# A change to a kernel

A Trainium2 kernel in raw Bass. Each change is traced through the code before it is run; then its result is given, and at the end why.

## The inputs

From the reference program:

~~~python
D_MODEL = 1024
BATCH = 1
SEQ = 256
DEPTH = 1
HEAD_DIM = 64
NSA_HEADS = 8
NSA_KV_GROUPS = 2
NSA_HPG = NSA_HEADS // NSA_KV_GROUPS
NSA_WIDTH = NSA_HEADS * HEAD_DIM
NSA_KV_COLS = NSA_KV_GROUPS * HEAD_DIM
FOX_HEADS = 8
FOX_WIDTH = FOX_HEADS * HEAD_DIM
CMP_BLOCK = 32
CMP_STRIDE = 16
CMP_HIDDEN = 256
SEL_BLOCK = 64
SEL_TOPN = 16
SEL_Q_BLOCK = 32
WINDOW = 512
Q_BLOCK = 128
N_EXPERTS = 32
TOP_K = 4
D_FF = D_MODEL
SWIGLU_LIMIT = 7.0
SWIGLU_ALPHA = 1.702
RMS_EPS = 1e-6
NEG_INF = -1e30
FORCED_SCORE = 1e9
S1 = NSA_WIDTH
S2 = S1 + 6 * NSA_KV_COLS
S3 = S2 + 3 * NSA_HEADS
S4 = S3 + 3 * FOX_WIDTH
S5 = S4 + FOX_HEADS
D_IN = S5 + 2 * D_MODEL
kernel_name = 'hybrid_nsa_fox_moe_block'
~~~

The reference program's inputs, by name, type and shape:

~~~text
x: float32 [1, 256, 1024]
g_attn: float32 [1, 1024]
w_in: float32 [1, 1024, 4896]
qn_nsa: float32 [1, 64]
kn_cmp: float32 [1, 64]
kn_sel: float32 [1, 64]
kn_win: float32 [1, 64]
pos_cmp_k: float32 [1, 32, 64]
w_ck1: float32 [1, 2048, 256]
b_ck1: float32 [1, 256]
w_ck2: float32 [1, 256, 64]
b_ck2: float32 [1, 64]
pos_cmp_v: float32 [1, 32, 64]
w_cv1: float32 [1, 2048, 256]
b_cv1: float32 [1, 256]
w_cv2: float32 [1, 256, 64]
b_cv2: float32 [1, 64]
b_nsa_gate: float32 [1, 24]
qn_fox: float32 [1, 64]
kn_fox: float32 [1, 64]
b_forget: float32 [1, 8]
w_up_nsa: float32 [1, 512, 1024]
w_up_fox: float32 [1, 512, 1024]
b_merge: float32 [1, 2048]
w_out: float32 [1, 1024, 1024]
g_mlp: float32 [1, 1024]
w_router: float32 [1, 1024, 32]
b_router: float32 [1, 32]
w_e_gate: float32 [1, 32, 1024, 1024]
b_e_gate: float32 [1, 32, 1024]
w_e_up: float32 [1, 32, 1024, 1024]
b_e_up: float32 [1, 32, 1024]
w_e_down: float32 [1, 32, 1024, 1024]
b_e_down: float32 [1, 32, 1024]
~~~

## The kernel

This version passes the check below. Parts that the changes do not touch are left out, as marked.

~~~python
from contextlib import ExitStack
import concourse.bass as bass
from concourse import mybir
ALU = mybir.AluOpType
ACT = mybir.ActivationFunctionType
F32 = mybir.dt.float32
F32R = mybir.dt.float32r
I32 = mybir.dt.int32
AX = mybir.AxisListType
P = 128
T = 256
NT = T // P
D = 1024
KD = D // P
# ... lines 15 to 21 left out
E = 32
C = 64
ROUNDS = T // C
TOPK = 4
EPS = 1e-6
# ... lines 27 to 32 left out
IN_HEADS = EX_SLOTS
STEPS = 4
# ... lines 35 to 38 left out
R_GA, R_GM, R_PK, R_PV, R_BK1, R_BV1, R_BM = 0, 8, 16, 32, 48, 50, 52
R_QN, R_KC, R_KS, R_KW, R_QF, R_KF, R_ALL = 68, 69, 70, 71, 72, 73, 74
B_GATE, B_CK2, B_CV2, B_ROUTER, B_ALL = 0, 32, 96, 160, 192
def build(nc, a, out):
    with ExitStack() as ctx:
        def sb(name, shape, dt=F32):
            return ctx.enter_context(nc.sbuf_tensor(name, shape, dt))
        def sem(name):
            return ctx.enter_context(nc.semaphore(name))
        banks = [ctx.enter_context(nc.psum_tensor(f"bank{i}", [P, 512], F32)) for i in range(4)]
        bank45 = ctx.enter_context(nc.psum_tensor("bank45", [P, 2, 512], F32))
        bank67 = ctx.enter_context(nc.psum_tensor("bank67", [P, 2, 512], F32))
        PJ = [banks[0], banks[1]]
        S = [banks[2], banks[3]]
        TB = [bank45[:, 0, :], bank45[:, 1, :]]
        OB = [bank67[:, 0, :], bank67[:, 1, :]]
# ... lines 55 to 64 left out
        with ExitStack() as parts:
            oT_lo = parts.enter_context(nc.sbuf_tensor("oT_lo", [P, 4, 2, T], F32R))
        OT_PLACE = (0, 3, 1, 2)
        heads = sb("heads", [P, 7168])
# ... lines 69 to 74 left out
        w_c2 = sb("w_c2", [P, 2, 2, DH])
        w_r = sb("w_r", [P, KD, E])
        ident = sb("ident", [P, P])
        causal = sb("causal", [P, T])
        before = sb("before", [P, P])
        upto = sb("upto", [P, P])
        ones = sb("ones", [P, P])
        spread = sb("spread", [NC, P])
        own_head = sb("own_head", [P, HN])
        cmask = sb("cmask", [P, NT, NC])
        cneg = sb("cneg", [P, NT, NC])
        slot_no = sb("slot_no", [P, C])
        t_pos = sb("t_pos", [P, NT])
        small = sb("small", [P, 760])
        route = sb("route", [P, (ROUNDS * E + 2 * STEPS) * 4])
        in_tile = sb("in_tile", [P, NT * E])
# ... lines 91 to 96 stand in the diff
        def tok(off, n):
            return rows[:, off:off + NT * n * DE].rearrange("p (t h d) -> p t h d", t=NT, h=n)
        o = 0
        q_tok = tok(o, HN); o += NT * HN * DE
        ks_tok = tok(o, G); o += NT * G * DE
# ... lines 102 to 114 left out
        def feat(off, n):
            return heads[0:DE, off:off + n * T].rearrange("p (h t) -> p h t", t=T)
        qT, ksT, kwT = feat(0, HN), feat(2048, G), feat(2560, G)
        fqT, fkT = feat(3072, HF), feat(5120, HF)
        yT = heads[:, 4096:6144].rearrange("p (k t) -> p k t", t=T)
        yT_hi, yT_lo = hT_hi, hT_lo
        def hb(off, n=512):
            return heads[:, off:off + n]
        hflat_x = hT[:, :, :].rearrange("p k t -> p (k t)")
        ex_lead = [hflat_x[:, 512 * i:512 * i + 512].rearrange("p (k s) -> p k s", s=2 * C) for i in range(2)]
        ex_tail = hflat_x[:, 1024:1536].rearrange("p (k s) -> p k s", s=2 * C)
# ... lines 126 to 134 stand in the diff
        pr = [work[:, 768 + 384 * i:1152 + 384 * i] for i in range(2)]
        prT = [work[:, 1536 + 384 * i:1920 + 384 * i] for i in range(2)]
        cur = [0]
        def sm_(n, shape=None, **kw):
            v = small[:, cur[0]:cur[0] + n]
# ... lines 140 to 142 left out
        ss = sm_(2); rr = sm_(2); minus_half = sm_(8)
# ... lines 144 to 152 left out
        above = sm_(64, "p (t e) -> p t e", t=NT)
        tot = sm_(8)
# ... lines 155 to 168 left out
        count = work[:, 320:384].rearrange("p (t e) -> p t e", t=NT)
        chosen = work[:, 384:448].rearrange("p (t e) -> p t e", t=NT)
        comb = work[:, 448:512].rearrange("p (t e) -> p t e", t=NT)
        hot = work[:, 1536:1792].rearrange("p (t u s) -> p t u s", t=NT, u=2)
# ... lines 173 to 179 stand in the diff
            "vec_in", "small_in", "ebias_in", "bdown_in", "out_sent"))
        ring_in = [sem(f"ring_in{i}") for i in range(EX_SLOTS)] + [sem("in_heads")]
        vrow_set, pool_step, consts_made = map(sem, ("vrow_set", "pool_step", "consts_made"))
        mean_made, inv_made = sem("mean_made"), sem("inv_made")
        v_step, a_step, v_loop_step = sem("vector_step"), sem("scalar_step"), sem("vector_loop_step")
        vec_turned, vec_kept = sem("vec_turned"), sem("vec_kept")
        xn_made, xn_turned, hT_made = sem("xn_made"), sem("xn_turned"), sem("hT_made")
        hT_hi_made, hT_lo_made = sem("hT_hi_made"), sem("hT_lo_made")
        hi_made, chunk_used = sem("hi_made"), sem("chunk_used")
        lo_made, lo_made_v = sem("low_made_by_gpsimd"), sem("low_made_by_vector")
        proj_done, proj_read_a, proj_read_v = sem("proj_done"), sem("proj_read_a"), sem("proj_read_v")
        gates_kept, gates_tanh, f_abs, f_exp, f_ln, f_neg = map(sem, (
            "gates_kept", "gates_tanh", "f_abs", "f_exp", "f_ln", "f_neg"))
        f_summed, f_placed = sem("f_summed"), sem("f_placed")
        kv_turned, blk_made, hid_done, hid_in, hid_tanh, hid_made, hid_rows, hid_turned = map(sem, (
            "kv_turned", "blk_made", "hid_done", "hid_in", "hid_tanh", "hid_made", "hid_rows", "hid_turned"))
        ck_done, ck_kept, ck_turned, ck_ready = map(sem, ("ck_done", "ck_kept", "ck_turned", "ck_ready"))
        turned, kept_a, kept_v = sem("turned"), sem("kept_a"), sem("kept_v")
        cs_done, cs_max, cs_exp, cp_made, cp_turned, cpT_made, co_done, co_kept = map(sem, (
            "cs_done", "cs_max", "cs_exp", "cp_made", "cp_turned", "cpT_made", "co_done", "co_kept"))
        s_done, s_max, p_made, p_turned, pT_made, o_done, o_kept = map(sem, (
            "s_done", "s_max", "p_made", "p_turned", "pT_made", "o_done", "o_kept"))
        merge_done, merge_made = sem("merge_done"), sem("merge_made")
        o_turned, oT_hi_made, oT_lo_made, up_done, y_made, yT_hi_made, yT_lo_made, out_used, out_done = map(sem, (
            "o_turned", "oT_hi_made", "oT_lo_made", "up_done", "y_made", "yT_hi_made", "yT_lo_made", "out_used",
            "out_done"))
        squared, xn_ready, summed, lg_moved, lg_exp, comb_made = map(sem, ("squared", "xn_ready", "summed", "lg_moved", "lg_exp", "comb_made"))
        lg_done, sel_made, pos_done, route_made, comb_turned, combT_made, bd_done, bd_added = map(sem, (
# ... lines 208 to 213 stand in the diff
        g_made, sig_made, up_read, eh_made, eh_turned, ehT_made = map(sem, (
            "g_made", "sig_made", "up_read", "eh_made", "eh_turned", "ehT_made"))
        y_kept, spread_done, added, rows_added = map(sem, (
            "y_kept", "spread_done", "added", "rows_added"))
# ... lines 218 to 223 left out
        MERGE_AT = {m: i for i, m in enumerate(m for m in range(24) if m % 3 != 2)}
        INVERTED = [rr[:, 0:1], rr[:, 1:2]] + [rrq[:, 0:G]] * 4 + [rrq] * 5 + [ck_r[0:NC, :], rrq] \
            + [rr[:, 0:1], rr[:, 1:2]]
        N_INV = len(INVERTED)
        CHAIN = 2
        block = ctx.enter_context(nc.Block())
# ... lines 230 to 248 left out
        slot_of = {name: RING[i % len(RING)] for i, name in enumerate(in_ring)}
        slot_of["cv1"] = IN_HEADS
        view, arrives, n_in = {}, {}, [0] * (EX_SLOTS + 1)
        for name, pieces, k, n in BLOCKS:
            s = slot_of[name]
            place = heads if s == IN_HEADS else ring[:, s, :]
            view[name] = place[:, 0:k * n].rearrange("p (k n) -> p k n", k=k)
            n_in[s] += 16 * len(pieces)
            arrives[name] = (s, n_in[s])
# ... lines 258 to 270 stand in the diff
        def split_piece(j):
            if j < MERGE:
                name, k = SPLIT[j // KD], j % KD
                n = view[name].shape[2]
# ... lines 275 to 279 left out
            if j < OUT:
                c = j - UP
                return [(view[name][:, :, P * c:P * c + P], (slice(4 * m, 4 * m + 4), q))
                        for m, name in enumerate(("up_nsa", "up_fox"))], ["up_nsa", "up_fox"]
            kk = j - OUT
            name = f"out{kk // 4}"
            return [(view[name][:, kk % 4, :].rearrange("p (a b) -> p a b", b=P), (slice(0, KD), q))], [name]
        def keep_low(eng, vec, j, made):
            eng.wait_ge(hi_made, j + 1)
            for w, (k, n) in split_piece(j)[0]:
                last = vec.tensor_tensor(w_lo[:, k, n], w, w_hi[:, k, n], ALU.subtract)
            last.then_inc(made, 1)
# ... lines 292 to 296 left out
        def ex_place(m, h, u, first=False):
            if first:
                return HEAD.index((m, h))
            i = [(bm, bh) for bm, bh, _ in BODY].index((m, h))
            return len(BODY) * (u + BODY[i][2]) - 2 + i
# ... lines 302 to 306 left out
        def _(sp):
            for t in range(NT):
                sp.dma_start(x[:, t, :], a["x"][0, P * t:P * t + P, :]).then_inc(x_in[t], 16)
            def load(name, pieces):
                for src, c0, w in pieces:
                    sp.dma_start(view[name][:, :, c0:c0 + w], src).then_inc(ring_in[slot_of[name]], 16)
            load("kv", BLOCKS[0][1][:1])
            sp.wait_ge(vrow_set, 1)
            for r0, nr, name in ((R_GA, 8, "g_attn"), (R_GM, 8, "g_mlp"), (R_BK1, 2, "b_ck1"), (R_BV1, 2, "b_cv1"),
                                 (R_BM, 16, "b_merge")):
                sp.dma_start(vrow[r0:r0 + nr, :], a[name][0].rearrange("(r n) -> r n", r=nr)).then_inc(vec_in, 16)
            load("kv", BLOCKS[0][1][1:])
            for r0, name in ((R_QN, "qn_nsa"), (R_KC, "kn_cmp"), (R_KS, "kn_sel"), (R_KW, "kn_win"),
                             (R_QF, "qn_fox"), (R_KF, "kn_fox")):
                sp.dma_start(vrow[r0:r0 + 1, 0:DH], a[name]).then_inc(vec_in, 16)
            sp.dma_start(gain_m[:, :].rearrange("p (h k) -> p h k", h=2),
                         a["g_mlp"][0].rearrange("(h p k) -> p h k", h=2, p=P)).then_inc(gain_in, 16)
            for r0, name in ((R_PK, "pos_cmp_k"), (R_PV, "pos_cmp_v")):
                sp.dma_start(vrow[r0:r0 + 16, :], a[name][0].rearrange("(r u) d -> r (u d)", u=2)).then_inc(vec_in, 16)
            def load_half(m, h, e, place):
                src = a[ex_src[m]][0, bass.ds(e, 1)] if not isinstance(e, int) else a[ex_src[m]][0, e:e + 1]
                src = src.rearrange("o (h p k) n -> h p (o k n)", h=2, p=P)
                s = EX_ORDER[place % EX_SLOTS]
                sp.dma_start(ring[:, s, :], src[h]).then_inc(ring_in[s], 16)
# ... lines 331 to 337 stand in the diff
                if isinstance(it, int):
                    e, e_before, now, prev = it, it - 1, it, it - 1
                else:
                    e = sp.snap(sp.to_reg(it & (E - 1)), min_val=0, max_val=E - 1)
                    e_before = sp.snap(sp.to_reg((it - 1) & (E - 1)), min_val=0, max_val=E - 1)
                    now, prev = sp.to_reg(it), sp.to_reg(it - 1)
                freed_by = [(half_done["up"], prev), (mat_done["up"], prev), (half_done["gate"], now),
                            (half_done["down"], prev), (mat_done["down"], prev), (mat_done["gate"], now)]
                for i, (m, h, back) in enumerate(BODY):
# ... lines 347 to 353 stand in the diff
                        sp.wait_ge(*freed_by[i])
                    load_half(m, h, e_before if back else e, place)
            for i, (name, pieces, k, n) in enumerate(BLOCKS):
                if name == "out1":
                    expert_head(0, 1)
                if name == "cv1":
                    sp.wait_ge(squared, NT)
                elif in_ring.index(name) >= len(RING):
                    for user in freed[in_ring[in_ring.index(name) - len(RING)]]:
# ... lines 363 to 368 stand in the diff
            with sp.Fori(STEPS, E, STEPS) as base:
                for u in range(STEPS):
                    expert_body(base, u)
            sp.wait_ge(route_made, 1)
            total = sp.value_load(total_i[0:1, 0:1], min_val=E, max_val=ROUNDS * E)
            last_step = sp.value_load(total_i[0:1, 1:2], min_val=E - 1, max_val=ROUNDS * E - 1)
            with sp.If(total > E):
                with sp.Fori(E, total, STEPS) as base:
                    for u in range(STEPS):
                        expert_body(base, u)
            sp.wait_ge(mat_done["up"], last_step)
            load_half("down", 0, E - 1, ex_place("down", 0, STEPS - 1))
            sp.wait_ge(half_done["gate"], total)
            load_half("down", 1, E - 1, ex_place("down", 1, STEPS - 1))
            for t in range(NT):
                if t == 0:
                    sp.wait_ge(added, total + total)
                else:
                    sp.wait_ge(rows_added, total + total)
                sp.dma_start(out[0, P * t:P * t + P, :], x[:, t, :]).then_inc(out_sent, 16)
            sp.wait_ge(out_sent, 32)
        @block.gpsimd
        def _(pool):
            n = [0]
            def step(ins):
                n[0] += 1
                ins.then_inc(pool_step, 1)
                pool.wait_ge(pool_step, n[0])
# ... lines 397 to 447 left out
            def invert():
                r = INVERTED[turn[0]]
                turn[0] += 1
                pool.wait_ge(mean_made, turn[0])
                nc.gpsimd.tensor_tensor(r, r, minus_half[0:r.shape[0], 0:r.shape[1]], ALU.pow).then_inc(inv_made, 1)
            for t in range(NT):
                invert()
            for j in range(0, N_SPLIT, 2):
                b, k = j // KD, j % KD
                if b >= 1 and k == 0:
                    invert()
                if b == 5 and k == 0:
                    invert()
                keep_low(pool, nc.gpsimd, j, lo_made)
# ... lines 462 to 468 stand in the diff
        def _(act):
            n = [0]
            def step(ins):
                n[0] += 1
                ins.then_inc(a_step, 1)
                act.wait_ge(a_step, n[0])
# ... lines 475 to 480 left out
            def square_out(t):
                return heads[:, 2048 + D * t:2048 + D * t + D]
            def square_rows(t):
                nc.scalar.activation(square_out(t), x[:, t, :],
                                     ACT.Square, accum_out=ss[:, t:t + 1]).then_inc(squared, 1)
# ... lines 486 to 488 left out
            def keep_high(j):
                parts, names = split_piece(j)
# ... lines 491 to 495 left out
            def keep_high_tile(t):
                for j in range(2):
                    act.wait_ge(hT_made, 2 * t + j + 1)
                    k, q = slice(4 * j, 4 * j + 4), slice(P * t, P * t + P)
                    nc.scalar.activation(hT_hi[:, k, q], hT[:, k, q], ACT.Copy).then_inc(hT_hi_made, 1)
# ... lines 501 to 508 left out
            for i in range(12):
# ... lines 510 to 521 left out
                if b == 0:
                    if t == 0:
                        act.wait_ge(xn_turned, 4)
# ... lines 525 to 529 left out
                elif b == 1:
                    nc.scalar.activation(vw[:, t], ps[:, 128:256].rearrange("p (g d) -> p g d", g=G), ACT.Copy)
                    nc.scalar.activation(gates[:, t], ps[:, 256:288], ACT.Copy).then_inc(gates_kept, 1)
                    nc.scalar.activation(sq[i % 2][:, 0:P], ps[:, 0:128], ACT.Square).then_inc(proj_read_a, 1)
                    if t == 1:
# ... lines 535 to 540 left out
                        nc.scalar.activation(fa[:, :, :], fb[:, :, :], ACT.Ln, bias=1.0).then_inc(f_ln, 1)
                elif b == 5:
                    nc.scalar.activation(fv[:, t], ps[:, :].rearrange("p (h d) -> p h d", h=HF), ACT.Copy).then_inc(proj_read_a, 1)
# ... lines 544 to 558 left out
            for m in range(24):
# ... lines 560 to 566 left out
                if m in MERGE_AT:
                    c = MERGE_AT[m]
                    act.wait_ge(merge_done, c + 1)
                    nc.scalar.activation(mergeT[:, c, :], PJ[c % 2][:, 0:T], ACT.Tanh, scale=0.5,
                                         bias=scaled[:, c:c + 1]).then_inc(merge_made, 1)
                    keep_high(MERGE + c + 3)
            for mix in range(2):
                for j in range(2):
                    act.wait_ge(o_turned, 2 * mix + j + 1)
                    nc.scalar.activation(oT_hi[:, OT_PLACE[2 * mix + j]], (S, TB)[mix][j][:, :].rearrange("p (k t) -> p k t", k=2),
                                         ACT.Copy).then_inc(oT_hi_made, 1)
# ... lines 578 to 580 left out
            for c in range(KD):
                if c:
                    act.wait_ge(up_done, c)
                keep_high(UP + c + 3)
                act.wait_ge(y_made, c + 1)
                nc.scalar.activation(yT_hi[:, c, :], yT[:, c, :], ACT.Copy).then_inc(yT_hi_made, 1)
# ... lines 587 to 603 stand in the diff
                last = nc.scalar.activation(xn[:, t, :].rearrange("q (h k p) -> q h p k", h=2, p=P),
                                            x[:, t, :].rearrange("q (h p k) -> q h p k", h=2, p=P),
                                            ACT.Copy, scale=rr[:, t:t + 1])
            last.then_inc(xn_ready, 1)
            act.wait_ge(lg_moved, 1)
            nc.scalar.activation(lg[:, :, :], lg[:, :, :], ACT.Exp).then_inc(lg_exp, 1)
            def keep_hot(done):
                act.wait_ge(hotw_turned, done)
                nc.scalar.activation(hotT, bank45[:, 1, 0:T].rearrange("p (t q) -> p t q", t=NT), ACT.Copy).then_inc(hotT_made, 1)
            def keep_y(done):
                act.wait_ge(mat_done["down"], done)
                nc.scalar.activation(e_y, banks[3][:, :], ACT.Copy).then_inc(y_kept, 1)
# ... lines 616 to 622 left out
            act.wait_ge(route_made, 1)
            total = act.value_load(total_i[0:1, 0:1], min_val=E, max_val=ROUNDS * E)
# ... lines 625 to 632 left out
        def _(dve):
            n = [0]
            def step(ins):
                n[0] += 1
                ins.then_inc(v_step, 1)
                dve.wait_ge(v_step, n[0])
            n_inv = [0]
            def inv_rms(dst, src, width):
                nc.vector.tensor_scalar(dst, src, 1.0 / width, EPS, ALU.mult, ALU.add).then_inc(mean_made, 1)
                n_inv[0] += 1
                dve.wait_ge(inv_made, n_inv[0])
            def norm_row_tile(t, made):
                inv_rms(rr[:, t:t + 1], ss[:, t:t + 1], D)
                nc.vector.tensor_scalar(xn[:, t, :], x[:, t, :], rr[:, t:t + 1], None, ALU.mult).then_inc(made, 1)
            def keep_hT_tile(gain_col, bank_list, base, t):
                for j in range(2):
                    dve.wait_ge(xn_turned, base + 2 * t + j + 1)
                    nc.vector.tensor_tensor(hT[:, 4 * j:4 * j + 4, P * t:P * t + P],
                                            bank_list[2 * t + j][:, :].rearrange("p (k q) -> p k q", k=4),
                                            col(vcol[:, gain_col + 4 * j:gain_col + 4 * j + 4], P), ALU.mult).then_inc(hT_made, 1)
            for t in range(NT):
                dve.wait_ge(squared, t + 1)
# ... lines 655 to 662 left out
            def keep_low_tile(t):
                q = slice(P * t, P * t + P)
                dve.wait_ge(hT_made, 2 * t + 2)
# ... lines 666 to 715 left out
            nc.vector.tensor_copy(hid_a, S[0][:, 0:P]).then_inc(hid_rows, 1)
# ... lines 717 to 732 left out
            nc.vector.scalar_tensor_tensor(out=hflat, in0=hid_b, scalar=1.0, in1=hid_a, op0=ALU.add, op1=ALU.mult).then_inc(hid_made, 1)
            dve.wait_ge(f_summed, 1)
            nc.vector.tensor_copy(b_router, OB[0][:, 32:64])
            nc.vector.tensor_copy(fk_tok[:, :, :, DH], OB[0][:, 0:16].rearrange("p (t h) -> p t h", t=NT)).then_inc(f_placed, 1)
            for t in range(NT):
                head_norm(8 + t, 0, HF, fq_tok[:, t, :, 0:DH])
                if t == 0:
# ... lines 740 to 746 left out
                    nc.vector.tensor_copy(vc16, S[1][0:NC, P:2 * P]).then_inc(ck_kept, 1)
# ... lines 748 to 788 left out
            nc.vector.tensor_copy(cpT, S[1][:, 0:T].rearrange("p (t q) -> p t q", t=NT)).then_inc(cpT_made, 1)
            dve.wait_ge(co_done, 1)
            nc.vector.tensor_copy(o_nsa[:, 0, :], OB[0])
            nc.vector.tensor_copy(o_nsa[:, 1, :], OB[1]).then_inc(co_kept, 1)
# ... lines 793 to 802 left out
            def keep_pT(m):
                dve.wait_ge(p_turned, m + 1)
                nc.vector.tensor_copy(prT[m % 2], TB[m % 2][:, 0:384]).then_inc(pT_made, 1)
# ... lines 806 to 822 left out
            def keep_low_o(mix):
                for j in range(2):
                    dve.wait_ge(o_turned, 2 * mix + j + 1)
# ... lines 826 to 843 left out
            for c in range(KD):
                dve.wait_ge(up_done, c + 1)
                ps = PJ[c % 2]
                step(nc.vector.scalar_tensor_tensor(out=yT[:, c, :], in0=mergeT[:, c, :], scalar=1.0, in1=ps[:, 0:T],
                                                    op0=ALU.add, op1=ALU.mult))
                step(nc.vector.scalar_tensor_tensor(out=tmp_up, in0=mergeT[:, KD + c, :], scalar=1.0, in1=ps[:, T:2 * T],
                                                    op0=ALU.add, op1=ALU.mult))
                nc.vector.tensor_tensor(yT[:, c, :], yT[:, c, :], tmp_up, ALU.add).then_inc(y_made, 1)
                dve.wait_ge(y_made, c + 1)
# ... lines 853 to 858 stand in the diff
            step(nc.vector.tensor_scalar(less_hi[:, :], less_hi[:, :], -1.0, None, ALU.mult))
            for e in range(2):
# ... lines 861 to 879 stand in the diff
                                                      in1=b_router, op0=ALU.mult, op1=ALU.add)
            step(last)
            for t in range(NT):
                last = nc.vector.max(top8[:, t, :], logits[:, t, :])
            step(last)
            fourth = top8[:, :, TOPK - 1:TOPK].to_broadcast([P, NT, E])
            nc.vector.tensor_tensor(equal, logits, fourth, ALU.is_equal)
            step(nc.vector.tensor_tensor(above[:, :, :], logits, fourth, ALU.is_gt))
            nc.vector.tensor_tensor(lg[:, :, :], logits, top8[:, :, 0:1].to_broadcast([P, NT, E]), ALU.subtract).then_inc(lg_moved, 1)
            step(nc.vector.tensor_reduce(tot[:, 0:2], above[:, :, :], AX.X, ALU.add))
            nc.vector.tensor_scalar(tot[:, 2:4], tot[:, 0:2], -1.0, float(TOPK), ALU.mult, ALU.add)
            step(nc.vector.tensor_tensor_scan(work[:, 320:384], in_tile[:, :], work[:, 256:320], 0.0, ALU.mult, ALU.add))
            step(nc.vector.tensor_tensor(count, count, col(tot[:, 2:4], E), ALU.is_le))
            step(nc.vector.tensor_tensor(count, count, equal, ALU.mult))
            nc.vector.tensor_tensor(chosen, above[:, :, :], count, ALU.add).then_inc(sel_made, 1)
            dve.wait_ge(sel_made, 1)
            dve.wait_ge(lg_exp, 1)
            step(nc.vector.tensor_tensor(comb, lg[:, :, :], chosen, ALU.mult))
            step(nc.vector.tensor_reduce(tot[:, 4:6], comb, AX.X, ALU.add))
            step(nc.vector.reciprocal(tot[:, 6:8], tot[:, 4:6]))
# ... lines 900 to 922 stand in the diff
                step(nc.vector.scalar_tensor_tensor(out=tot[:, 1:2], in0=tot[:, 0:1], scalar=float(C * r), in1=tot[:, 1:2],
                                                    op0=ALU.is_gt, op1=ALU.add))
            step(nc.vector.tensor_scalar(tot[:, 2:3], tot[:, 1:2], float(E), float(E), ALU.mult, ALU.add))
            step(nc.vector.tensor_scalar(tot[:, 3:4], tot[:, 2:3], -1.0, None, ALU.add))
            nc.vector.tensor_copy(total_i[:, :], tot[0:1, 2:4]).then_inc(route_made, 1)
            def expert(it, u, first):
# ... lines 929 to 933 left out
                rv = route[:, :].rearrange("p (s j) -> p s j", j=4)
# ... lines 935 to 939 left out
                if u % 2 == 0:
                    for t in range(NT):
# ... lines 942 to 944 left out
                        last.then_inc(hot_made, 1)
# ... lines 946 to 968 left out
            def keep_hT(done):
                dve.wait_ge(eh_turned, done)
                nc.vector.tensor_copy(e_hT, bank45[:, 0, :].rearrange("p (k h s) -> p k h s", h=2, s=C)).then_inc(ehT_made, 1)
            def next_sel(it, u):
# ... lines 973 to 975 left out
                nc.vector.tensor_copy(e_sel[:, (u + 1) % 2, :].rearrange("p (h s) -> p h s", h=2),
                                      sel.to_broadcast([P, 2, C])).then_inc(sel_ready, 1)
            def keep_x(i, u):
# ... lines 979 to 983 left out
                nc.vector.tensor_tensor(dst, banks[0][:, :].rearrange("p (k s) -> p k s", s=2 * C),
                                        col(gain_m[:, c:c + 4], 2 * C), ALU.mult).then_inc(ex_made, 1)
            def add_biases():
                for t in range(NT):
                    dve.wait_ge(bd_done, t + 1)
                    for h in range(2):
                        last = nc.vector.tensor_tensor(x[:, t, 512 * h:512 * h + 512], x[:, t, 512 * h:512 * h + 512],
                                                       bank67[:, h, :], ALU.add)
                    last.then_inc(bd_added, 1)
            def add_rows(i):
                for j in range(4):
                    t, h = j // 2, j % 2
                    dve.wait_ge(spread_done, i * 4 + j + 1)
# ... lines 997 to 1009 stand in the diff
                for u in range(STEPS):
                    expert(base + u, u, False)
            keep_hT(total)
            add_rows(dve.value_load(total_i[0:1, 1:2], min_val=E - 1, max_val=ROUNDS * E - 1))
        @block.tensor
        def _(pe):
            mm = nc.tensor.matmul
            def turn_rows(src, t, bank_list):
                for j in range(2):
                    for k in range(4):
                        c = P * (4 * j + k)
                        last = nc.tensor.transpose(bank_list[2 * t + j][:, P * k:P * k + P], src[:, t, c:c + P], ident[:, :])
                    last.then_inc(xn_turned, 1)
            pe.wait_ge(consts_made, 1)
            pe.wait_ge(vec_in, 16 * 13)
            nc.tensor.transpose(TB[0][:, 0:R_ALL], vrow[:, :], ident[0:R_ALL, 0:R_ALL]).then_inc(vec_turned, 1)
# ... lines 1026 to 1029 left out
            def project(i, name, n):
# ... lines 1031 to 1037 left out
                if t == 0:
# ... lines 1039 to 1042 left out
                    for k in range(KD):
                        pe.wait_ge((lo_made, lo_made_v)[k % 2], KD // 2 * b + k // 2 + 1)
# ... lines 1045 to 1082 left out
            nc.tensor.transpose(S[0][:, P:2 * P], hid_a, ident[:, :]).then_inc(hid_turned, 1)
# ... lines 1084 to 1088 left out
            mm(OB[0][:, 8:16], upto[:, :], fb[:, 1, :], start=False, stop=True).then_inc(f_summed, 1)
# ... lines 1090 to 1104 left out
            mm(S[1][:, 0:P], spread[:, :], vc16, start=True, stop=True).then_inc(ck_turned, 1)
# ... lines 1106 to 1140 left out
            def scores(m):
# ... lines 1142 to 1145 left out
                mm(S[m % 2][:, P:384], q[:, h, P:T], k[:, g, :], start=True, stop=True).then_inc(s_done, 1)
# ... lines 1147 to 1167 left out
            def merge(c):
                if c >= 2:
                    pe.wait_ge(merge_made, c - 1)
                pe.wait_ge(*low_done(MERGE + c + 1))
# ... lines 1172 to 1180 left out
            def turn_outputs(mix):
                pe.wait_ge(o_kept, (2, 3)[mix])
                for j in range(2):
# ... lines 1184 to 1188 left out
                    last.then_inc(o_turned, 1)
            def lift(c, mix):
                if mix == 0:
                    if c >= 2:
                        pe.wait_ge(y_made, c - 1)
                    pe.wait_ge(*low_done(UP + c + 1))
# ... lines 1195 to 1219 left out
            pe.wait_ge(pT_made, 24)
            turn_outputs(1)
            for c in range(KD):
                if c >= 2:
# ... lines 1224 to 1232 stand in the diff
                    mm(ps, yT_lo[:, kk, q], w_hi[:, hs, w], start=False, stop=False)
                    last = mm(ps, yT_hi[:, kk, q], w_lo[:, hs, w], start=False, stop=(kk == KD - 1))
                return last
            for kk in range(4):
                pe.wait_ge(yT_lo_made, kk + 1)
                pe.wait_ge(*low_done(OUT + kk + 1))
# ... lines 1239 to 1273 stand in the diff
                for k in range(4):
                    c = P * (4 * half + k)
                    for t in range(NT):
                        last = mm(banks[0][:, P * k:P * k + P], xn[:, t, c:c + P], hot[:, t, :, :].rearrange("p u s -> p (u s)"),
                                  start=(t == 0), stop=(t == NT - 1))
                last.then_inc(gathered, 1)
            def product(m, h, bank, lhs, it, base, u, first=False):
                place = ex_place(m, h, u, first)
                s, nth = EX_ORDER[place % EX_SLOTS], place // EX_SLOTS + 1
                pe.wait_ge(ring_in[s], n_in[s] + 16 * nth + base * (16 * fills // STEPS))
                w = ring[:, s, :].rearrange("p (k n) -> p k n", k=4)
                if h == 0 and m != "down":
                    pe.wait_ge(sel_ready, it + 1)
                    mm(bank[:, :], e_sel[:, u % 2, :], bias_parts[:, (m == "up") * 1, :], start=True, stop=False)
                for k in range(4):
                    kk = 4 * h + k
# ... lines 1290 to 1293 left out
            def scatter(i, t):
# ... lines 1295 to 1299 left out
                for h in range(2):
                    if t == 1:
                        pe.wait_ge(added, i * 2 + h + 1)
                    mm(bank67[:, h, :], hotT[C * h:C * h + C, t, :], e_y[C * h:C * h + C, :], start=True, stop=True).then_inc(spread_done, 1)
# ... lines 1304 to 1349 left out
            def bias_rows():
# ... lines 1351 to 1353 left out
                for t in range(NT):
                    if t:
                        pe.wait_ge(bd_added, t)
                    for h in range(2):
# ... lines 1358 to 1373 stand in the diff
                expert(0, u)
            with pe.Fori(STEPS, total, STEPS) as base:
                for u in range(STEPS):
                    expert(base, u)
            turn_h(total)
            turn_hot(total)
            pe.wait_ge(ehT_made, total)
            product("down", 0, banks[3], h_of, None, total, -1)
            product("down", 1, banks[3], h_of, None, total, -1)
            scatter(last_step, 0)
            scatter(last_step, 1)
_INS = ['x', 'g_attn', 'w_in', 'qn_nsa', 'kn_cmp', 'kn_sel', 'kn_win', 'pos_cmp_k', 'w_ck1', 'b_ck1', 'w_ck2', 'b_ck2',
        'pos_cmp_v', 'w_cv1', 'b_cv1', 'w_cv2', 'b_cv2', 'b_nsa_gate', 'qn_fox', 'kn_fox', 'b_forget', 'w_up_nsa',
        'w_up_fox', 'b_merge', 'w_out', 'g_mlp', 'w_router', 'b_router', 'w_e_gate', 'b_e_gate', 'w_e_up', 'b_e_up',
# ... lines 1388 to 1403 left out
~~~

## The check

Each version is built for the chip and then run in the instruction-level simulator with its race detector on. The run must end, and the outputs must be finite and agree with the reference within bounds. A version can fail by a data race, a semaphore race, a deadlock, NaN or inf, wrong values, a read of memory that it has not written, or a refusal by the build. The simulator fills memory that was never written with NaN and refuses most reads of bytes that still belong to an earlier tile. The race detector takes semaphore waits and drains, with what follows from them, as order. Queue order serves between TensorE's matmuls and transposes, except in the row-tile case below; on another engine it does not order a compute instruction's write after an earlier compute instruction's read, whatever the distance. It also counts as data races, when nothing orders them, two engines on one PSUM bank and 32-partition quadrant, reads included; two matmuls from different row tiles of one tiling mode into one bank and quadrant; and two Pool instructions in which different Q7 cores both read or both write the same 16 partitions, the cores being counted from each operand's start partition. A wait on an engine's compute instruction covers its earlier compute instructions. Most reads of SBUF or PSUM bytes last written under another tensor's name are refused, padding included.

## Change 1, to the kernel above

~~~diff
--- before.py
+++ after.py
@@ -91,6 +91,9 @@
         round_off = sb("round_off", [P, ROUNDS])
         total_i = sb("total_i", [1, 2], I32)
         e_sel = sb("e_sel", [P, 2, 2 * C], F32R)
+        with ExitStack() as parts:
+            bias_parts = parts.enter_context(nc.sbuf_tensor("bias_parts", [P, 2, 512], F32R))
+        e_bias = sb("e_bias", [P, 2, 512])
         sel_cols = sb("sel_cols", [P, 2, E])
         less_hi = sb("less_hi", [P, 1])
         gain_m = sb("gain_m", [P, KD])
@@ -126,9 +129,7 @@
         e_g, e_sig, e_u, e_h, e_y = (hb(2560 + 512 * i) for i in range(5))
         e_hT = hb(5120).rearrange("p (k h s) -> p k h s", h=2, s=C)
         b_down = heads[0:E, 6144:7168]
-        e_bias = heads[:, 1024:2048].rearrange("p (m n) -> p m n", m=2)
         bias_hi = oT_hi[:, 0:2].rearrange("p a b t -> p (a b t)").rearrange("p (m n) -> p m n", m=2)
-        bias_parts = oT_lo[:, 0:2].rearrange("p a b t -> p (a b t)").rearrange("p (m n) -> p m n", m=2)
         sq = [work[:, 512 * i:512 * i + 512] for i in range(2)]
         blk = [work[:, 1024 + 512 * i:1536 + 512 * i].rearrange("p (m g i) -> p m g i", m=16, g=G) for i in range(2)]
         sm = [work[:, 384 * i:384 * i + 384] for i in range(2)]
@@ -173,7 +174,6 @@
         hotw = work[:, 640:896].rearrange("p (t u s) -> p t u s", t=NT, u=2)
         hotT = work[:, 896:1152].rearrange("p (t q) -> p t q", t=NT)
         combT = work[0:E, 1152:1408].rearrange("p (t q) -> p t q", t=NT)
-        rv0 = route[:, 0:8]
         logits = work[:, 1472:1536].rearrange("p (t e) -> p t e", t=NT)
         x_in = [sem(f"x_in{t}") for t in range(NT)]
         vec_in, small_in, ebias_in, bdown_in, out_sent = map(sem, (
@@ -208,6 +208,7 @@
             "lg_done", "sel_made", "pos_done", "route_made", "comb_turned", "combT_made", "bd_done", "bd_added"))
         hot_made, gathered, ex_made = sem("hot_made"), sem("gathered"), sem("ex_made")
         bias_hi_made, bias_made, sel_ready, gain_in = map(sem, ("bias_hi_made", "bias_made", "sel_ready", "gain_in"))
+        last_half, load_counted = sem("last_out_half"), sem("load_counted")
         hotw_made, hotw_turned, hotT_made = sem("hotw_made"), sem("hotw_turned"), sem("hotT_made")
         half_done = {m: sem(f"expert_{m}_half_done") for m in ("gate", "up", "down")}
         mat_done = {m: sem(f"expert_{m}_done") for m in ("gate", "up", "down")}
@@ -258,13 +259,18 @@
         SPLIT = ["kv", "kw", "q", "fk", "fq", "fv"]
         N_SPLIT = KD * len(SPLIT)
         MERGE, UP, OUT, N_PIECES = N_SPLIT, N_SPLIT + 16, N_SPLIT + 16 + KD, N_SPLIT + 16 + 2 * KD
+        LOW_BY_VECTOR = [OUT + 3, OUT + 5, OUT + 7]
         def low_done(j):
-            return (lo_made, j - N_SPLIT // 2)
+            piece, by_vector = j - 1, sum(v < j for v in LOW_BY_VECTOR)
+            if piece in LOW_BY_VECTOR:
+                return (lo_made_v, N_SPLIT // 2 + by_vector)
+            return (lo_made, j - N_SPLIT // 2 - by_vector)
         freed = {name: [(lo_made, KD // 2 * (b + 1)), (lo_made_v, KD // 2 * (b + 1))] for b, name in enumerate(SPLIT)}
         freed["ck1"] = [(hid_done, 1)]
         freed |= {f"merge{i}": [low_done(MERGE + 4 * i + 4)] for i in range(4)}
         freed |= {"up_nsa": [low_done(OUT)], "up_fox": [low_done(OUT)]}
-        ex_freed = [(o_turned, 4), low_done(OUT), (y_made, KD), low_done(OUT + 4), low_done(OUT + KD)] + [(out_done, 2)] * 3
+        ex_freed = [[(o_turned, 4)], [low_done(OUT)], [(y_made, KD)], [low_done(OUT + 3), low_done(OUT + 4)],
+                    [low_done(OUT + 7), low_done(OUT + 8)]] + [[(out_done, 2)]] * 3
         def quarter(j):
             q = (j - N_SPLIT) % 4
             return slice(P * q, P * q + P)
@@ -331,7 +337,8 @@
             def expert_head(first, end):
                 for m, h in HEAD[first:end]:
                     sp.wait_ge(vrow_set, 1)
-                    sp.wait_ge(*ex_freed[ex_place(m, h, 0, True)])
+                    for user in ex_freed[ex_place(m, h, 0, True)]:
+                        sp.wait_ge(*user)
                     load_half(m, h, 0, ex_place(m, h, 0, True))
             def expert_body(base, u):
                 it = base + u
@@ -347,7 +354,8 @@
                     place = ex_place(m, h, u - back)
                     first = isinstance(it, int) and it == 1
                     if first and place < EX_SLOTS:
-                        sp.wait_ge(*ex_freed[place])
+                        for user in ex_freed[place]:
+                            sp.wait_ge(*user)
                     elif first and (m, h) == ("up", 0):
                         sp.wait_ge(half_done["gate"], 1)
                     else:
@@ -363,6 +371,11 @@
                         sp.wait_ge(*user)
                 if i:
                     load(name, pieces)
+                if name == "fk":
+                    for q in range(4):
+                        for m, bias in enumerate(("b_e_gate", "b_e_up")):
+                            sp.dma_start(e_bias[E * q:E * q + E, m, :],
+                                         a[bias][0][:, 512 * (q // 2):512 * (q // 2) + 512]).then_inc(ebias_in, 16)
             expert_head(1, len(HEAD))
             for u in range(1, STEPS):
                 expert_body(0, u)
@@ -462,7 +475,8 @@
                 if b >= 1 and k == 6:
                     invert()
             for j in range(N_SPLIT, N_PIECES):
-                keep_low(pool, nc.gpsimd, j, lo_made)
+                if j not in LOW_BY_VECTOR:
+                    keep_low(pool, nc.gpsimd, j, lo_made)
             for t in range(NT):
                 invert()
         @block.scalar
@@ -587,17 +601,14 @@
             for kk in range(3, KD):
                 if kk == 3:
                     act.wait_ge(up_done, KD)
-                    for q in range(4):
-                        for m, name in enumerate(("b_e_gate", "b_e_up")):
-                            act.dma_start(e_bias[E * q:E * q + E, m, :],
-                                          a[name][0][:, 512 * (q // 2):512 * (q // 2) + 512]).then_inc(ebias_in, 16)
                 else:
                     act.wait_ge(out_used, kk - 3)
                 keep_high(OUT + kk)
-            act.wait_ge(ebias_in, 16 * 8)
-            nc.scalar.activation(bias_hi, e_bias, ACT.Copy).then_inc(bias_hi_made, 1)
-            for t in range(NT):
-                act.wait_ge(summed, t + 1)
+                if kk == 5:
+                    act.wait_ge(ebias_in, 16 * 8)
+                    nc.scalar.activation(bias_hi, e_bias[:, :, :], ACT.Copy).then_inc(bias_hi_made, 1)
+            for t in range(NT):
+                act.wait_ge(summed, (1, 3)[t])
                 square_rows(t)
             for t in range(NT):
                 act.wait_ge(inv_made, N_INV - NT + t + 1)
@@ -853,6 +864,7 @@
                 if c:
                     keep_low_y(c - 1)
             keep_low_y(KD - 1)
+            keep_low(dve, nc.vector, OUT + 3, lo_made_v)
             step(nc.vector.tensor_reduce(sel_cols[:, :, :], ident[:, :].rearrange("p (h q e) -> p h e q", h=2, q=2), AX.X, ALU.add))
             step(nc.vector.tensor_reduce(less_hi[:, :], ident[:, :].rearrange("p (h q e) -> p h q e", h=2, q=2)[:, :, 1, :],
                                          AX.XY, ALU.add))
@@ -861,19 +873,32 @@
                 last = nc.vector.tensor_copy(e_sel[:, e, :].rearrange("p (h s) -> p h s", h=2),
                                              sel_cols[:, :, e:e + 1].to_broadcast([P, 2, C]))
                 last.then_inc(sel_ready, 1)
+            keep_low(dve, nc.vector, OUT + 5, lo_made_v)
             dve.wait_ge(bias_hi_made, 1)
-            nc.vector.scalar_tensor_tensor(out=bias_parts, in0=bias_hi, scalar=less_hi[:, 0:1], in1=e_bias,
+            nc.vector.scalar_tensor_tensor(out=bias_parts[:, :, :], in0=bias_hi, scalar=less_hi[:, 0:1], in1=e_bias[:, :, :],
                                            op0=ALU.mult, op1=ALU.add).then_inc(bias_made, 1)
-            for t in range(NT):
-                dve.wait_ge(out_done, 1 + t)
-                for h in range(2):
-                    last = nc.vector.scalar_tensor_tensor(out=x[:, t, 512 * h:512 * h + 512], in0=(S, TB)[t][h][:, :], scalar=0.5,
-                                                          in1=x[:, t, 512 * h:512 * h + 512], op0=ALU.mult, op1=ALU.add)
-                last.then_inc(summed, 1)
-                keep_hT_tile(R_GM, [PJ[0], PJ[1], OB[0], OB[1]], 4, t)
-            for t in range(NT):
-                dve.wait_ge(squared, NT + t + 1)
-                inv_rms(rr[:, t:t + 1], ss[:, t:t + 1], D)
+            keep_low(dve, nc.vector, OUT + 7, lo_made_v)
+            def add_out(t, h):
+                return nc.vector.scalar_tensor_tensor(out=x[:, t, 512 * h:512 * h + 512], in0=(S, TB)[t][h][:, :], scalar=0.5,
+                                                      in1=x[:, t, 512 * h:512 * h + 512], op0=ALU.mult, op1=ALU.add)
+            def mean_of(t):
+                nc.vector.tensor_scalar(rr[:, t:t + 1], ss[:, t:t + 1], 1.0 / D, EPS, ALU.mult, ALU.add).then_inc(mean_made, 1)
+                n_inv[0] += 1
+            dve.wait_ge(out_done, 1)
+            add_out(0, 0)
+            add_out(0, 1).then_inc(summed, 1)
+            dve.wait_ge(last_half, 1)
+            add_out(1, 0).then_inc(summed, 1)
+            out_banks = [PJ[0], PJ[1], OB[0], OB[1]]
+            keep_hT_tile(R_GM, out_banks, 4, 0)
+            dve.wait_ge(squared, NT + 1)
+            mean_of(0)
+            dve.wait_ge(out_done, 2)
+            add_out(1, 1).then_inc(summed, 1)
+            keep_hT_tile(R_GM, out_banks, 4, 1)
+            dve.wait_ge(squared, NT + 2)
+            mean_of(1)
+            dve.wait_ge(inv_made, n_inv[0])
             dve.wait_ge(lg_done, 2)
             for t in range(NT):
                 last = nc.vector.scalar_tensor_tensor(out=logits[:, t, :], in0=PJ[0][:, E * t:E * t + E], scalar=rr[:, t:t + 1],
@@ -900,23 +925,21 @@
             nc.vector.tensor_tensor(comb, comb, col(tot[:, 6:8], E), ALU.mult).then_inc(comb_made, 1)
             dve.wait_ge(comb_made, 1)
             dve.wait_ge(pos_done, 1)
-            for t in range(NT):
-                last = nc.vector.scalar_tensor_tensor(out=above[:, t, :], in0=TB[1][:, E * t:E * t + E], scalar=1.0,
-                                                      in1=chosen[:, t, :], op0=ALU.add, op1=ALU.mult)
-            step(last)
+            step(nc.vector.scalar_tensor_tensor(out=above[:, :, :], in0=TB[1][:, 0:NT * E].rearrange("p (t e) -> p t e", t=NT),
+                                                scalar=1.0, in1=chosen, op0=ALU.add, op1=ALU.mult))
+            for t in range(NT):
+                nc.vector.scalar_tensor_tensor(out=hot[:, t, :, :], in0=slot_no[:, :].unsqueeze(1).to_broadcast([P, 2, C]), scalar=1.0,
+                                               in1=above[:, t, 0:2].unsqueeze(2).to_broadcast([P, 2, C]),
+                                               op0=ALU.add, op1=ALU.is_equal).then_inc(hot_made, 1)
             steps = ROUNDS * E
             rt = route[:, 0:steps * 4].rearrange("p (r e j) -> p r e j", r=ROUNDS, e=E)
             for t in range(NT):
                 last = nc.vector.tensor_tensor(rt[:, :, :, t], above[:, t, :].unsqueeze(1).to_broadcast([P, ROUNDS, E]),
                                                col(round_off[:, :], E), ALU.add)
-            step(last)
-            for t in range(NT):
-                for i in range(2):
-                    last = nc.vector.tensor_scalar(hot[:, t, i, :], slot_no[:, :], rv0[:, 4 * i + t:4 * i + t + 1], None, ALU.is_equal)
-                last.then_inc(hot_made, 1)
             for t in range(NT):
                 last = nc.vector.tensor_copy(rt[:, :, :, 2 + t], comb[:, t, :].unsqueeze(1).to_broadcast([P, ROUNDS, E]))
             step(last)
+            dve.wait_ge(load_counted, 1)
             step(nc.vector.tensor_reduce(tot[:, 0:1], TB[1][:, 2 * E:3 * E], AX.X, ALU.max))
             step(nc.vector.tensor_scalar(tot[:, 1:2], tot[:, 0:1], float(C), None, ALU.is_gt))
             for r in range(2, ROUNDS):
@@ -997,13 +1020,13 @@
                     ins = nc.vector.tensor_tensor(x[:, t, 512 * h:512 * h + 512], x[:, t, 512 * h:512 * h + 512],
                                                   bank67[:, j % 2, :], ALU.add)
                     ins.then_inc(added if t == 0 else rows_added, 1)
-            dve.wait_ge(route_made, 1)
-            total = dve.value_load(total_i[0:1, 0:1], min_val=E, max_val=ROUNDS * E)
             dve.wait_ge(gain_in, 16)
             keep_x(-1, -1)
             dve.wait_ge(comb_turned, 1)
             nc.vector.tensor_copy(combT, bank45[0:E, 1, T:2 * T].rearrange("p (t q) -> p t q", t=NT)).then_inc(combT_made, 1)
             expert(0, 0, True)
+            dve.wait_ge(route_made, 1)
+            total = dve.value_load(total_i[0:1, 0:1], min_val=E, max_val=ROUNDS * E)
             for u in range(1, STEPS):
                 expert(u, u, False)
             with dve.Fori(STEPS, total, STEPS) as base:
@@ -1224,9 +1247,9 @@
                     lift(c, 0)
                 lift(c, 1).then_inc(up_done, 1)
             turned_banks = [PJ[0], PJ[1], OB[0], OB[1]]
-            def out_piece(kk, t):
+            def out_piece(kk, t, halves=(0, 1)):
                 q, w = slice(P * t, P * t + P), quarter(OUT + kk)
-                for h in range(2):
+                for h in halves:
                     ps = (S, TB)[t][h][:, :].rearrange("p (a b) -> p a b", b=P)
                     hs = slice(4 * h, 4 * h + 4)
                     mm(ps, yT_hi[:, kk, q], w_hi[:, hs, w], start=(kk == 0), stop=False)
@@ -1239,35 +1262,47 @@
                 out_piece(kk, 0)
                 out_piece(kk, 1).then_inc(out_used, 1)
             pe.wait_ge(yT_lo_made, KD)
-            for t in range(NT):
-                for kk in range(4, KD):
-                    if t == 0:
-                        pe.wait_ge(*low_done(OUT + kk + 1))
-                    elif kk == KD - 1:
-                        pe.wait_ge(summed, 1)
-                        turn_rows(x, 0, turned_banks)
-                    last = out_piece(kk, t)
-                last.then_inc(out_done, 1)
-            def router(t):
-                for k in range(KD):
+            for kk in range(4, KD):
+                pe.wait_ge(*low_done(OUT + kk + 1))
+                last = out_piece(kk, 0)
+            last.then_inc(out_done, 1)
+            for kk in range(4, KD):
+                last = out_piece(kk, 1, (0,))
+            last.then_inc(last_half, 1)
+            def turn_sums(t, j):
+                for k in range(4):
+                    c = P * (4 * j + k)
+                    last = nc.tensor.transpose(turned_banks[2 * t + j][:, P * k:P * k + P], x[:, t, c:c + P], ident[:, :])
+                last.then_inc(xn_turned, 1)
+            pe.wait_ge(summed, 1)
+            turn_sums(0, 0)
+            turn_sums(0, 1)
+            for kk in range(4, KD):
+                last = out_piece(kk, 1, (1,))
+            last.then_inc(out_done, 1)
+            def router(t, j):
+                pe.wait_ge(hT_made, 4 + 2 * t + j + 1 if t else 6)
+                for k in range(4 * j, 4 * j + 4):
                     last = mm(PJ[0][:, E * t:E * t + E], hT[:, k, P * t:P * t + P], w_r[:, k, :], start=(k == 0), stop=(k == KD - 1))
-                last.then_inc(lg_done, 1)
-            pe.wait_ge(hT_made, 6)
-            router(0)
+                return last
             pe.wait_ge(summed, 2)
-            turn_rows(x, 1, turned_banks)
-            pe.wait_ge(hT_made, 8)
-            router(1)
+            turn_sums(1, 0)
+            router(0, 0)
+            pe.wait_ge(summed, 3)
+            turn_sums(1, 1)
+            router(0, 1).then_inc(lg_done, 1)
+            router(1, 0)
+            router(1, 1).then_inc(lg_done, 1)
             def keep_warm(n):
                 for _ in range(n):
                     mm(S[0][:, 0:P], ident[:, :], ones[:, :], start=True, stop=True)
-            keep_warm(14)
+            keep_warm(8)
             pe.wait_ge(sel_made, 1)
             mm(TB[1][:, 0:E], before[:, :], chosen[:, 0, :], start=True, stop=True)
             mm(TB[1][:, E:2 * E], ones[:, :], chosen[:, 0, :], start=True, stop=False)
-            mm(TB[1][:, E:2 * E], before[:, :], chosen[:, 1, :], start=False, stop=True)
+            mm(TB[1][:, E:2 * E], before[:, :], chosen[:, 1, :], start=False, stop=True).then_inc(pos_done, 1)
             mm(TB[1][:, 2 * E:3 * E], ones[:, :], chosen[:, 0, :], start=True, stop=False)
-            mm(TB[1][:, 2 * E:3 * E], ones[:, :], chosen[:, 1, :], start=False, stop=True).then_inc(pos_done, 1)
+            mm(TB[1][:, 2 * E:3 * E], ones[:, :], chosen[:, 1, :], start=False, stop=True).then_inc(load_counted, 1)
             def gather(n, half, newest):
                 if newest:
                     pe.wait_ge(hot_made, n)
@@ -1358,16 +1393,16 @@
                         last = mm(bank67[:, h, :], combT[:, t, :], b_down[:, 512 * h:512 * h + 512], start=True, stop=True)
                     last.then_inc(bd_done, 1)
             pe.wait_ge(xn_ready, 1)
-            keep_warm(10)
+            keep_warm(3)
             gather(2, 0, True)
             pe.wait_ge(comb_made, 1)
-            pe.wait_ge(route_made, 1)
             for t in range(NT):
                 last = nc.tensor.transpose(bank45[0:E, 1, T + P * t:T + P * t + P], comb[:, t, :], ident[:, :])
             last.then_inc(comb_turned, 1)
             pe.wait_ge(bias_made, 1)
-            keep_warm(4)
+            keep_warm(2)
             expert(0, 0, True)
+            pe.wait_ge(route_made, 1)
             total = pe.value_load(total_i[0:1, 0:1], min_val=E, max_val=ROUNDS * E)
             last_step = pe.value_load(total_i[0:1, 1:2], min_val=E - 1, max_val=ROUNDS * E - 1)
             for u in range(1, STEPS):
~~~

### Trace

1. Hunks in order.
- `bias_parts` (F32R) is allocated and freed at once; `e_bias` becomes an `sb` tensor of the same shape behind it. The old views go, and so does `rv0`.
- New semaphores `last_half` and `load_counted`.
- `LOW_BY_VECTOR` moves pieces OUT+3, OUT+5, OUT+7 from Pool to DVE; `low_done` and `ex_freed` are recounted, and SP waits on lists.
- The `e_bias` DMAs move from ACT to SP, after block "fk". The `bias_hi` copy moves to kk == 5. ACT waits `summed` 1 and 3.
- DVE: three `keep_low` calls, split `add_out`, `mean_of`, one merged `above` op, a new `hot` op, a `load_counted` wait, a later `route_made` wait.
- PE: out pieces split by half, `turn_sums`, a split `router`, `pos_done` moved two matmuls earlier, `route_made` waited later. Banks touched: S, TB, PJ, OB.

2. Counts. N_SPLIT = 48, MERGE = 48, UP = 64, OUT = 72, N_PIECES = 80. DVE pieces are 75, 77, 79. Pool has made 24 increments by piece 48, so piece p ≤ 74 gives `lo_made` = p−23: 74 gives 51, 76 gives 52, 78 gives 53.
- `low_done(73..75)` = 49, 50, 51.
- `low_done(76)` = (`lo_made_v`, 25).
- `low_done(77)` = 77−24−1 = 52, and `low_done(78)` = (v, 26).
- `low_done(79)` = 79−24−2 = 53, and `low_done(80)` = (v, 27).
All match the increments. `ex_freed[3]` waits 51 and v25, which covers pieces 72–75. `ex_freed[4]` waits 53 and v27, which covers 76–79.

3. Can two engines write one quarter of `w_lo` out of order? The quarter is (j−48) % 4. Piece 75 shares quarter 3 with piece 71 (Pool wrote it, the PE lifts read it). DVE waits `hi_made` 76, and ACT issues `keep_high(75)` after `up_done` 8, which follows `low_done(72)` and the last lift. Piece 77 shares with 73: `keep_high(77)` follows `out_used` 2. Piece 79 follows `out_used` 4. Each overwrite is ordered behind its readers.

4. Is there a cycle? DVE finishes `keep_low_y(7)` before `keep_low(75)`, so `yT_lo_made` 8 does not depend on it. ACT kk=5 needs `out_used` 2, which needs only Pool pieces 72 and 73. The bias copy needs `ebias_in` 128, from DMAs issued early. kk=7 needs `out_used` 4, hence v25, which DVE gives before it waits for `hi_made` 78. DVE then waits `bias_hi_made`, given after kk=5. The chain has no loop.

5. `e_bias` and `bias_parts` share bytes under two names. The eight DMAs fill partitions 0–127 for both m under the name `e_bias`. ACT reads them after 128 increments. DVE reads `e_bias` after `bias_hi_made` and writes `bias_parts` in place with an identical layout. PE reads `bias_parts` after `bias_made`. `bias_hi` overwrites `oT_hi`, whose last readers, the lifts, precede `up_done` 8, which ACT waited at kk=3. The growth is 4 KiB per partition; sizes in lines 55–74 are left out, so the total cannot be formed.

6. `summed` and `squared`. DVE raises `summed` to 1 after tile 0, 2 after `add_out(1, 0)`, 3 after `add_out(1, 1)`. ACT squares tile 1 at 3, when the row is complete. `add_out(1, 0)` reads TB[0] after `last_half`, while PE's remaining `out_piece(kk, 1, (1,))` writes TB[1], the other bank of `bank45`. `add_out(1, 1)` reads TB[1] after `out_done` 2. `turn_sums(1, 0)` reads columns 0–511 after `summed` 2, and `turn_sums(1, 1)` reads 512–1023 after 3. `xn_turned` runs 5, 6, 7, 8, as `keep_hT_tile` with base 4 expects.

7. Router. For t=0 the conditional yields 6 for both halves; for t=1 it yields 7 and 8. At 6, DVE has finished reading PJ[0] and PJ[1], so `router(0, 0)` may overwrite PJ[0]. The transposes of `turn_sums(1, 1)` between the two halves go to OB[1], so the written-bits of PJ[0] survive. `router(1, 0)` starts only after group 0 has closed. DVE reads PJ[0] after `lg_done` 2.

8. `mean_of(0)` no longer waits for Pool. Can `mean_made` be met by the wrong increment? Pool's waits are cumulative counts from one engine, and each inversion touches its own column of `rr`. `dve.wait_ge(inv_made, n_inv[0])` precedes the logits read of `rr`, which closes the question.

9. The new `hot` op computes (`slot_no`+1) == `above[:, t, 0:2]`, after `step` on `above`. Both inputs are SBUF, start at partition 0 and have three dims. The old form compared `slot_no` with `above` + `round_off[0]`; the value of `round_off` is set in lines left out. PE's `gather(2, 0, True)` waits `hot_made` 2 as before.

10. `pos_done` and bank TB[1]. PE issues, after `sel_made`:
- matmuls 1–3 into `TB[1][:, 0:64]`, the third with `.then_inc(pos_done, 1)`;
- matmuls 4–5 into `TB[1][:, 2 * E:3 * E]`, columns 64–95, the fifth with `.then_inc(load_counted, 1)`.
DVE runs `dve.wait_ge(pos_done, 1)` and then reads `TB[1][:, 0:NT * E]` on all 128 partitions. Is that read ordered against matmuls 4–5? Before it, DVE waits only on `sel_made`, `lg_exp`, its own steps, `comb_made` and `pos_done`. `pos_done` covers matmul 3 and earlier ones, not later ones. `load_counted` is waited only further down, before the `tensor_reduce`. PE has no wait between matmuls 3 and 4, so they are not held behind the read either. TB[1] is `bank45[:, 1, :]`, 512 fp32 values, a single bank, and `ones[:, :]` as the stationary operand makes matmuls 4–5 write all four quadrants. The Trainium skill, "PSUM — Partial Sum Buffer", states that a TensorE write and a VectorE read in one bank and quadrant collide even at disjoint columns. In the old code `pos_done` sat on matmul 5 and covered the whole bank. The pair is now unordered: two engines on one bank and quadrant.

11. Remaining places. PE's `comb` transposes into `bank45[0:E, 1, ...]` lost their `route_made` wait; they wait `hot_made` 2 and `comb_made`, both raised before DVE's `tensor_reduce` of `TB[1][:, 2 * E:3 * E]`. That is a second unordered pair on the same bank, in quadrant 0, unless the left-out head of `gather` orders it. The `value_load` calls on PE and DVE still follow `route_made`. The DVE `rt` adds lose their `step`, but the copies that follow write other columns and end in a `step`.

12. Weighing. The counts, the aliasing and the out-projection split close on printed lines. The first fault in program order is step 10: the DVE read of TB[1] has no semaphore order against matmuls 4–5 on any schedule, and the detector judges by order. The transpose against the reduce in step 11 comes later. A refusal for the extra 4 KiB would come earlier but cannot be shown. The forecast is a data race, a PSUM bank conflict on TB[1].

Verdict before the run: it fails with a data race (chance of passing: 6 in 100).

### Result

The version failed with a data race.

~~~text
PsumBankConflict: PSUM bank conflict (core 0): DVE READ(bank45) and the earlier PE WRITE(bank45) both use PSUM bank 5, partitions 0-31, and nothing orders them: the earlier instruction is PE instruction #1400 and engine DVE is only synchronized with PE instructions through #1398.
Prior Instruction I-4031 :  PE Matmult out=[dt.float32@bank45_set+576:[[1024, 128], [1, 32]]] in=[dt.float32@work_set+416:[[2304, 128], [1, 32]], dt.float32@ones_set:[[128, 128], [1, 128]]] start_tensor_calc=False stop_tensor_calc=True tile_size=(128, 128) tile_position=(0, 0)  update:S[load_counted]++1
Current Instruction I-1873 : DVE TensorScalarPtr wait:S[pos_done]>=1 out=[dt.float32@small_set+344:[[760, 128], [1, 64]]] in=[dt.float32@bank45_set+512:[[1024, 128], [1, 64]], 1, dt.float32@work_set+384:[[2304, 128], [1, 64]]] op0=AluOpType.add reverse0=False op1=AluOpType.mult reverse1=False apply_transpose=False is_tensor_scalar_addr=False is_scalar_tensor_tensor=True is_tensor_tensor_scan=False negate_second_output=False  update:S[vector_step]++1
~~~

## Trying a fix

Step 10 found this fault. PE #1400 is its matmul 5, in PSUM bank 5 at columns 64-95, carrying `load_counted`; #1398 is matmul 3, carrying `pos_done`. I-1873 is the `above` read of columns 0-63. Step 11's pair is the same slip; moving the load counts to `OB[1]` separates both.

~~~diff
--- before.py
+++ after.py
@@ -941,5 +941,5 @@
             step(last)
             dve.wait_ge(load_counted, 1)
-            step(nc.vector.tensor_reduce(tot[:, 0:1], TB[1][:, 2 * E:3 * E], AX.X, ALU.max))
+            step(nc.vector.tensor_reduce(tot[:, 0:1], OB[1][:, 0:E], AX.X, ALU.max))
             step(nc.vector.tensor_scalar(tot[:, 1:2], tot[:, 0:1], float(C), None, ALU.is_gt))
             for r in range(2, ROUNDS):
@@ -1302,6 +1302,6 @@
             mm(TB[1][:, E:2 * E], ones[:, :], chosen[:, 0, :], start=True, stop=False)
             mm(TB[1][:, E:2 * E], before[:, :], chosen[:, 1, :], start=False, stop=True).then_inc(pos_done, 1)
-            mm(TB[1][:, 2 * E:3 * E], ones[:, :], chosen[:, 0, :], start=True, stop=False)
-            mm(TB[1][:, 2 * E:3 * E], ones[:, :], chosen[:, 1, :], start=False, stop=True).then_inc(load_counted, 1)
+            mm(OB[1][:, 0:E], ones[:, :], chosen[:, 0, :], start=True, stop=False)
+            mm(OB[1][:, 0:E], ones[:, :], chosen[:, 1, :], start=False, stop=True).then_inc(load_counted, 1)
             def gather(n, half, newest):
                 if newest:
~~~

`router(1, 1)` waits for `hT_made` 8, so DVE has read `OB[1]` before the counts overwrite it. `gather(2, 0, True)` waits for `hot_made` 2, which orders the `comb` transposes after the last DVE read of `TB[1]`. The next printed writers of `bank67` are `scatter` and `bias_rows`; PE runs both after its `route_made` wait, and DVE raises `route_made` after the reduce. No count or space changes. The remaining risk is a left-out bank user or a hidden race in the later `route_made` order. Chance of passing: 85 in 100.

The patched version passed the check.

The run confirms that both PSUM conflicts on bank 5 are gone; the patched version was not run on a chip. The patch cures the fault: the load counts and their reduce use `OB[1]`, still ordered by `load_counted`, and the early `pos_done` stays. It gives up no part of the change. The forecast's "the last DVE read of `TB[1]`" is false: DVE reads it again for `combT`, after `comb_turned`. "Step 11's pair is the same slip" is also inexact: that pair comes from the `route_made` wait that moved behind the `comb` transposes, not from the moved `pos_done`.

## Why change 1 failed

The deciding rule comes from the Trainium skill, "PSUM — Partial Sum Buffer": two engines on one bank and quadrant collide even at different columns. In the original kernel `pos_done` stood on the last of the five counting matmuls and covered the whole bank.

A chip would be harmed if the two accesses overlapped in time: the page reports status 1004 and mostly wrong read data (not run on a chip).

The trace in hindsight. Step 10 decided it.

Step 4, "needs only Pool pieces 72 and 73", is false: `out_used` 2 also needs `yT_lo_made` 2, which DVE gives earlier, so no loop arises.

Step 11, "the left-out head of `gather`", is false: the head is printed and holds only `pe.wait_ge(hot_made, n)`. The transpose and the reduce were therefore unordered (not run alone), and the patched version does not have that pair.

Step 5 guessed that `e_bias` takes the freed bytes of `bias_parts`, and rested on the left-out `lift` body. Step 12's statement that the aliasing closes on printed lines is therefore false. The patched version settles, for the check, the doubts over the 4 KiB of space and over `round_off`.

To carry over. When a semaphore increment moves to an earlier matmul so that a PSUM reader can start sooner, check whether the later matmuls write the same bank and quadrant; disjoint columns do not separate them.
